# Row-max and negation step of the sparse-attention softmax in mixer C's Vector-engine loop (c_dve)

A Trainium2 kernel in raw Bass, reviewed for correctness before it was run.

## The reference

~~~python
import math
import jax, jax.numpy as jnp
from jax import lax
import numpy as np
D_MODEL = 2048
BATCH = 1
SEQ = 256
DEPTH = 2
PLE_DIM = 256
D_FF = 4 * D_MODEL
NORM_EPS = 1e-6
ROPE_THETA = 500000.0
ROPE_FRACTION = 4
QBLK = 128
A_WIDTH = D_MODEL // 2
A_DV = 128
A_HEADS = A_WIDTH // A_DV
A_DC = A_DV // 2
A_IN = 3 * A_WIDTH
DIFF_SUBLN_EPS = 1e-5
B_WIDTH = D_MODEL // 2
B_HEAD = 64
B_HEADS = B_WIDTH // B_HEAD
DECAY_LORA = max(32, int(round(1.8 * D_MODEL ** 0.5 / 32)) * 32)
AAA_LORA = max(32, int(round(1.8 * D_MODEL ** 0.5 / 32)) * 32)
GATE_LORA = max(32, int(round(0.6 * D_MODEL ** 0.8 / 32)) * 32)
B_IN = 3 * B_WIDTH + DECAY_LORA + AAA_LORA + GATE_LORA
LNX_EPS = 64e-5
AB_IN = A_IN + B_IN
C_HEADS = 16
C_HEAD_DIM = D_MODEL // C_HEADS
C_KV_HEADS = 4
C_REP = C_HEADS // C_KV_HEADS
C_WIDTH = C_HEADS * C_HEAD_DIM
IDX_HEADS = 16
IDX_DIM = 64
TOPK_MAX = 256
LN_EPS = 1e-6
C_IN = C_WIDTH + 2 * C_KV_HEADS * C_HEAD_DIM + IDX_HEADS * IDX_DIM + IDX_DIM + IDX_HEADS
kernel_name = 'hybrid_diffattn_rwkv7_dsa_block'
def rms_norm(x, g, eps=NORM_EPS):
    xf = x.astype(jnp.float32)
    y = xf * lax.rsqrt(jnp.mean(xf * xf, axis=-1, keepdims=True) + eps)
    return (y * g.astype(jnp.float32)).astype(x.dtype)
def layer_norm(x, g, b, eps=LN_EPS):
    xf = x.astype(jnp.float32)
    mu = jnp.mean(xf, axis=-1, keepdims=True)
    var = jnp.mean(jnp.square(xf - mu), axis=-1, keepdims=True)
    y = (xf - mu) * lax.rsqrt(var + eps)
    return (y * g.astype(jnp.float32) + b.astype(jnp.float32)).astype(x.dtype)
def partial_rope(x, pos):
    dh = x.shape[-1]
    rot = dh // ROPE_FRACTION
    half = rot // 2
    inv_freq = ROPE_THETA ** (-(jnp.arange(half, dtype=jnp.float32) * 2.0 / rot))
    ang = pos.astype(jnp.float32)[..., None] * inv_freq
    cos = jnp.cos(ang)[:, :, None, :]
    sin = jnp.sin(ang)[:, :, None, :]
    x1 = x[..., :half].astype(jnp.float32)
    x2 = x[..., half:rot].astype(jnp.float32)
    r1 = (x1 * cos - x2 * sin).astype(x.dtype)
    r2 = (x2 * cos + x1 * sin).astype(x.dtype)
    return jnp.concatenate([r1, r2, x[..., rot:]], axis=-1)
def to_blocks(t, nb):
    return jnp.moveaxis(t.reshape((t.shape[0], nb, QBLK) + t.shape[2:]), 1, 0)
def diff_attention(q, k, v, lam, subln_g, lambda_init):
    B, T = q.shape[0], q.shape[1]
    nb = T // QBLK
    qb = to_blocks(q * (A_DC ** -0.5), nb)
    kpos = jnp.arange(T)
    def block(args):
        qblk, start = args
        s = jnp.einsum('bqhcd,bshcd->bhcqs', qblk, k).astype(jnp.float32)
        qpos = start + jnp.arange(QBLK)
        causal = kpos[None, :] <= qpos[:, None]
        s = jnp.where(causal, s, -jnp.inf)
        pm = jax.nn.softmax(s, axis=-1)
        attn = pm[:, :, 0] - lam * pm[:, :, 1]
        return jnp.einsum('bhqs,bshd->bqhd', attn.astype(v.dtype), v)
    out = lax.map(block, (qb, jnp.arange(nb) * QBLK))
    out = jnp.moveaxis(out, 0, 1).reshape(B, T, A_HEADS, A_DV)
    out = rms_norm(out, subln_g, DIFF_SUBLN_EPS) * (1.0 - lambda_init)
    return out.reshape(B, T, A_WIDTH)
def wkv7_scan(r, w, k, v, a, b):
    B, T, H, N = r.shape
    xs = tuple(jnp.moveaxis(t.astype(jnp.float32), 1, 0) for t in (r, w, k, v, a, b))
    def step(S, inp):
        r_t, w_t, k_t, v_t, a_t, b_t = inp
        sa = jnp.einsum('bhvk,bhk->bhv', S, a_t)
        S = S * w_t[:, :, None, :] + sa[..., None] * b_t[:, :, None, :] + v_t[..., None] * k_t[:, :, None, :]
        y = jnp.einsum('bhvk,bhk->bhv', S, r_t)
        return S, y
    S0 = jnp.zeros((B, H, N, N), jnp.float32)
    _, ys = lax.scan(step, S0, xs)
    return jnp.moveaxis(ys, 0, 1)
def rwkv7_time_mix(zb, mu, w0, w2, a0, a2, g2, k_k, k_a, r_k, lnx_g, lnx_b):
    B, T, _ = zb.shape
    prev = jnp.pad(zb, ((0, 0), (1, 0), (0, 0)))[:, :T]
    zb = zb + (prev - zb) * mu
    cuts = [B_WIDTH, 2 * B_WIDTH, 3 * B_WIDTH, 3 * B_WIDTH + DECAY_LORA, 3 * B_WIDTH + DECAY_LORA + AAA_LORA]
    r, k, v, xw, xa, xg = jnp.split(zb, cuts, axis=-1)
    w = -jax.nn.softplus(-(w0 + jnp.tanh(xw) @ w2)) - 0.5
    a = jax.nn.sigmoid(a0 + xa @ a2)
    g = jax.nn.sigmoid(xg) @ g2
    heads = lambda t: t.reshape(B, T, B_HEADS, B_HEAD)
    kk = heads(k * k_k).astype(jnp.float32)
    kk = kk / jnp.maximum(jnp.sqrt(jnp.sum(kk * kk, axis=-1, keepdims=True)), 1e-12)
    k = k * (1.0 + (a - 1.0) * k_a)
    decay = jnp.exp(-jnp.exp(w.astype(jnp.float32)))
    y = wkv7_scan(heads(r), heads(decay), heads(k), heads(v), -kk, kk * heads(a).astype(jnp.float32))
    mu_y = jnp.mean(y, axis=-1, keepdims=True)
    var_y = jnp.mean(jnp.square(y - mu_y), axis=-1, keepdims=True)
    y = (y - mu_y) * lax.rsqrt(var_y + LNX_EPS)
    y = y * lnx_g.reshape(B_HEADS, B_HEAD).astype(jnp.float32) + lnx_b.reshape(B_HEADS, B_HEAD).astype(jnp.float32)
    bonus = jnp.sum(heads(r) * heads(k) * r_k, axis=-1, keepdims=True) * heads(v)
    y = (y + bonus.astype(jnp.float32)).reshape(B, T, B_WIDTH) * g.astype(jnp.float32)
    return y.astype(zb.dtype)
def mixer_ab(u, pos, w_in, w_out, lq1, lk1, lq2, lk2, subln_g, mu, w0, w2, a0, a2, g2,
             k_k, k_a, r_k, lnx_g, lnx_b, lambda_init):
    B, T, _ = u.shape
    z = u @ w_in
    za, zb = z[..., :A_IN], z[..., A_IN:]
    qa, ka, va = jnp.split(za, 3, axis=-1)
    qa = partial_rope(qa.reshape(B, T, 2 * A_HEADS, A_DC), pos).reshape(B, T, A_HEADS, 2, A_DC)
    ka = partial_rope(ka.reshape(B, T, 2 * A_HEADS, A_DC), pos).reshape(B, T, A_HEADS, 2, A_DC)
    va = va.reshape(B, T, A_HEADS, A_DV)
    lam = (jnp.exp(jnp.sum(lq1.astype(jnp.float32) * lk1.astype(jnp.float32)))
           - jnp.exp(jnp.sum(lq2.astype(jnp.float32) * lk2.astype(jnp.float32))) + lambda_init)
    ya = diff_attention(qa, ka, va, lam, subln_g, lambda_init)
    yb = rwkv7_time_mix(zb, mu, w0, w2, a0, a2, g2, k_k, k_a, r_k, lnx_g, lnx_b)
    return jnp.concatenate([ya.astype(u.dtype), yb.astype(u.dtype)], axis=-1) @ w_out
def mixer_c(u, pos, w_in, w_out, idx_k_g, idx_k_b, topk):
    B, T, _ = u.shape
    z = u @ w_in
    c1 = C_WIDTH
    c2 = c1 + C_KV_HEADS * C_HEAD_DIM
    c3 = c2 + C_KV_HEADS * C_HEAD_DIM
    c4 = c3 + IDX_HEADS * IDX_DIM
    c5 = c4 + IDX_DIM
    q, k, v, qi, ki, wi = jnp.split(z, [c1, c2, c3, c4, c5], axis=-1)
    q = partial_rope(q.reshape(B, T, C_HEADS, C_HEAD_DIM), pos)
    k = partial_rope(k.reshape(B, T, C_KV_HEADS, C_HEAD_DIM), pos)
    v = v.reshape(B, T, C_KV_HEADS, C_HEAD_DIM)
    qi = partial_rope(qi.reshape(B, T, IDX_HEADS, IDX_DIM), pos)
    ki = partial_rope(layer_norm(ki, idx_k_g, idx_k_b)[:, :, None, :], pos)[:, :, 0]
    wi = wi * ((IDX_HEADS * IDX_DIM) ** -0.5)
    nb = T // QBLK
    kpos = jnp.arange(T)
    scale = C_HEAD_DIM ** -0.5
    gather = jax.vmap(lambda src, ix: src[ix])
    def block(args):
        qb, qib, wib, start = args
        qpos = start + jnp.arange(QBLK)
        causal = kpos[None, :] <= qpos[:, None]
        isc = jax.nn.relu(jnp.einsum('bqhd,bsd->bqhs', qib, ki))
        score = jnp.einsum('bqhs,bqh->bqs', isc, wib).astype(jnp.float32)
        score = jnp.where(causal[None], score, -jnp.inf)
        _, sel = lax.top_k(score, topk)
        valid = sel <= qpos[None, :, None]
        ks = gather(k, sel)
        vs = gather(v, sel)
        qg = qb.reshape(B, QBLK, C_KV_HEADS, C_REP, C_HEAD_DIM)
        s = jnp.einsum('bqgrd,bqkgd->bqgrk', qg, ks).astype(jnp.float32) * scale
        s = jnp.where(valid[:, :, None, None, :], s, -jnp.inf)
        pr = jax.nn.softmax(s, axis=-1)
        o = jnp.einsum('bqgrk,bqkgd->bqgrd', pr.astype(vs.dtype), vs)
        return o.reshape(B, QBLK, C_WIDTH)
    o = lax.map(block, (to_blocks(q, nb), to_blocks(qi, nb), to_blocks(wi, nb), jnp.arange(nb) * QBLK))
    o = jnp.moveaxis(o, 0, 1).reshape(B, T, C_WIDTH)
    return o @ w_out
def sq_relu_mlp(u, w_up, w_down):
    return jnp.square(jax.nn.relu(u @ w_up)) @ w_down
def setup_inputs(seed: int = 0) -> dict:
    key = jax.random.key(seed)
    ks = iter(jax.random.split(key, 48))
    f32 = jnp.float32
    NE = (DEPTH + 1) // 2
    NO = DEPTH // 2
    def dense(shape, fan_in, scale=1.0):
        return jax.random.normal(next(ks), shape, f32) * (scale * fan_in ** -0.5)
    def gain(shape):
        return 1.0 + 0.05 * jax.random.normal(next(ks), shape, f32)
    def small(shape, s=0.02):
        return s * jax.random.normal(next(ks), shape, f32)
    x = jax.random.normal(next(ks), (BATCH, SEQ, D_MODEL), f32)
    p = jax.random.normal(next(ks), (DEPTH, BATCH, SEQ, PLE_DIM), f32)
    offsets = jax.random.randint(next(ks), (BATCH, 1), 0, 4096, dtype=jnp.int32)
    positions = offsets + jnp.arange(SEQ, dtype=jnp.int32)[None, :]
    return {
        'x': x,
        'p': p,
        'positions': positions,
        'mix_pre_g': gain((DEPTH, D_MODEL)),
        'mix_post_g': gain((DEPTH, D_MODEL)),
        'mlp_pre_g': gain((DEPTH, D_MODEL)),
        'mlp_post_g': gain((DEPTH, D_MODEL)),
        'w_mlp_up': dense((DEPTH, D_MODEL, D_FF), D_MODEL),
        'w_mlp_down': dense((DEPTH, D_FF, D_MODEL), D_FF),
        'w_ple_proj': dense((DEPTH, PLE_DIM, D_MODEL), PLE_DIM),
        'w_ple_gate': dense((DEPTH, D_MODEL, D_MODEL), D_MODEL),
        'ple_post_g': gain((DEPTH, D_MODEL)),
        'ab_w_in': dense((NE, D_MODEL, AB_IN), D_MODEL),
        'ab_w_out': dense((NE, A_WIDTH + B_WIDTH, D_MODEL), A_WIDTH + B_WIDTH),
        'diff_lq1': small((NE, A_DC), 0.1),
        'diff_lk1': small((NE, A_DC), 0.1),
        'diff_lq2': small((NE, A_DC), 0.1),
        'diff_lk2': small((NE, A_DC), 0.1),
        'diff_subln_g': gain((NE, A_DV)),
        'rwkv_mu': jax.random.uniform(next(ks), (NE, B_IN), f32, 0.0, 1.0),
        'rwkv_w0': jax.random.uniform(next(ks), (NE, B_WIDTH), f32, -5.0, 1.0),
        'rwkv_w2': dense((NE, DECAY_LORA, B_WIDTH), DECAY_LORA, 0.1),
        'rwkv_a0': small((NE, B_WIDTH), 0.1),
        'rwkv_a2': dense((NE, AAA_LORA, B_WIDTH), AAA_LORA, 0.1),
        'rwkv_g2': dense((NE, GATE_LORA, B_WIDTH), GATE_LORA),
        'rwkv_k_k': 0.85 + small((NE, B_WIDTH), 0.05),
        'rwkv_k_a': gain((NE, B_WIDTH)),
        'rwkv_r_k': small((NE, B_HEADS, B_HEAD), 0.1),
        'rwkv_lnx_g': gain((NE, B_WIDTH)),
        'rwkv_lnx_b': small((NE, B_WIDTH), 0.02),
        'c_w_in': dense((NO, D_MODEL, C_IN), D_MODEL),
        'c_w_out': dense((NO, C_WIDTH, D_MODEL), C_WIDTH),
        'idx_k_g': gain((NO, IDX_DIM)),
        'idx_k_b': small((NO, IDX_DIM), 0.02),
    }
def reference(x, p, positions, mix_pre_g, mix_post_g, mlp_pre_g, mlp_post_g, w_mlp_up, w_mlp_down,
              w_ple_proj, w_ple_gate, ple_post_g, ab_w_in, ab_w_out, diff_lq1, diff_lk1, diff_lq2,
              diff_lk2, diff_subln_g, rwkv_mu, rwkv_w0, rwkv_w2, rwkv_a0, rwkv_a2, rwkv_g2, rwkv_k_k,
              rwkv_k_a, rwkv_r_k, rwkv_lnx_g, rwkv_lnx_b, c_w_in, c_w_out, idx_k_g, idx_k_b):
    T = x.shape[1]
    topk = min(TOPK_MAX, T // 4)
    h = x
    for i in range(DEPTH):
        j = i // 2
        u = rms_norm(h, mix_pre_g[i])
        if i % 2 == 0:
            lambda_init = 0.8 - 0.6 * math.exp(-0.3 * i)
            m = mixer_ab(u, positions, ab_w_in[j], ab_w_out[j], diff_lq1[j], diff_lk1[j], diff_lq2[j],
                         diff_lk2[j], diff_subln_g[j], rwkv_mu[j], rwkv_w0[j], rwkv_w2[j], rwkv_a0[j],
                         rwkv_a2[j], rwkv_g2[j], rwkv_k_k[j], rwkv_k_a[j], rwkv_r_k[j], rwkv_lnx_g[j],
                         rwkv_lnx_b[j], lambda_init)
        else:
            m = mixer_c(u, positions, c_w_in[j], c_w_out[j], idx_k_g[j], idx_k_b[j], topk)
        h = h + rms_norm(m, mix_post_g[i])
        u = rms_norm(h, mlp_pre_g[i])
        h = h + rms_norm(sq_relu_mlp(u, w_mlp_up[i], w_mlp_down[i]), mlp_post_g[i])
        e = p[i] @ w_ple_proj[i]
        gate = jax.nn.sigmoid(h @ w_ple_gate[i])
        h = h + rms_norm(e * gate, ple_post_g[i])
    return h
_drawn_inputs = setup_inputs
def setup_inputs(seed=0):
    import zlib
    import numpy as np
    out = dict(_drawn_inputs(seed))
    spreads = {}
    factors = {'diff_lq1': 3.369, 'rwkv_w2': 4.784, 'idx_k_b': 2.881, 'rwkv_lnx_b': 2.952}
    for name, (base, spread) in spreads.items():
        noise = np.random.default_rng([zlib.crc32(name.encode()), seed]).standard_normal(out[name].shape)
        drawn = base * np.exp(spread * noise) if base else spread * noise
        out[name] = __import__('jax').numpy.asarray(drawn.astype(out[name].dtype))
    for name, factor in factors.items():
        out[name] = (out[name] * factor).astype(out[name].dtype)
    return out
~~~

## The kernel before

This version passed the check below.

Parts that the change does not touch are left out, as marked.

~~~python
from contextlib import ExitStack, contextmanager
import math
import numpy as np
import concourse.bass as bass
from concourse import mybir
F32 = mybir.dt.float32
F32R = mybir.dt.float32r
BF16 = mybir.dt.bfloat16
I32 = mybir.dt.int32
ALU = mybir.AluOpType
ACT = mybir.ActivationFunctionType
AX = mybir.AxisListType
P = 128
T = 256
TT = T // P
D = 2048
KT = D // P
DFF = 4 * D
PLE = 256
AW = 1024
BW = 1024
A_HEADS, A_DV, A_DC = 8, 128, 64
B_HEADS, BH = 16, 64
LW, LA, LG = 96, 96, 256
B_IN = 3 * BW + LW + LA + LG
A_IN = 3 * AW
C_HEADS, C_KV, C_HD = 16, 4, 128
IDX_H, IDX_D = 16, 64
C_IN = C_HEADS * C_HD + 2 * C_KV * C_HD + IDX_H * IDX_D + IDX_D + IDX_H
TOPK = T // 4
THETA = 500000.0
LAMBDA_INIT = 0.8 - 0.6 * math.exp(0.0)
NORM_EPS, SUBLN_EPS, LNX_EPS, LN_EPS = 1e-6, 1e-5, 64e-5, 1e-6
CH = 64
NEG = -1e30
TAKEN = -3e38
W = 512
KB = 1024
C_W = (IDX_H * IDX_D + IDX_D + IDX_H) // 3
FULL = ("ab", "mlp0", "ple0", "c", "mlp1", "ple1")
# ... lines 41 to 63 left out
def build(nc, A, plan=FULL):
# ... lines 65 to 67 left out
    def sem(name):
        if name not in sems:
            sems[name] = ctx.enter_context(nc.semaphore(name))
        return sems[name]
    arena_bytes = 207 * KB + 768
    arena = ctx.enter_context(nc.sbuf_tensor("arena", [P, arena_bytes // 4], F32))
# ... lines 74 to 78 left out
    psum = ctx.enter_context(nc.psum_tensor("psum", [P, 8 * 512], F32))
# ... lines 80 to 164 left out
    WL = at("WL", [P, 8, 4], F32, 118.25)
    XA = [at("XA0", [P, 4, 8, P], F32, 80), at("XA1", [P, 5, 8, P], F32, 124)]
    AR = (slice(0, 4, 3), slice(0, 5, 4))
    XT = [[XA[tt][:, (i, (0, 1, 3, 4)[i])[tt]] for i in range(4)] for tt in range(TT)]
    MT = [at(f"MT{tt}", [P, 16, CH], F32, (96, 108)[tt]) for tt in range(TT)]
    Ti = [at(f"Ti{tt}", [P, 16, CH], F32, (100, 0)[tt]) for tt in range(TT)]
    Y1 = [at(f"Y1{tt}", [P, 16, CH], F32, (104, 4)[tt]) for tt in range(TT)]
    NT = at("NT", [P, TT, 16, CH], F32, 16)
    PT = at("PT", [P, TT, 16, CH], F32, 24)
    QT = at("QT", [P, TT, 16, CH], F32, 32)
# ... lines 175 to 177 left out
    ST = at("ST", [P, 2, 8, CH], F32, 203.5)
    sq0 = at("sq0", [P, BW], F32, 40)
    GAIN = {"ab_in": 0, "c_in": 1, "mlp0": 2, "mlp1": 3}
# ... lines 181 to 319 left out
    GROUPS = ((0, 0), (0, 1), (1, 0), (1, 1), (0, 2), (1, 2), (0, 3), (1, 3))
# ... lines 321 to 372 left out
    def act_tiled_first(act, st, s, n, gain):
        prev = prv[st]
        tail_act(act, prev, 0)
        split_hi(act, s, 1, n)
        tail_act(act, prev, 1, True)
        for g in (0, 1):
            G_out(act, st, g, gain, True)
        tail_act(act, prev, 1, False)
        split_hi(act, s, 2, n)
        split_hi(act, s, 3, n)
        for g in (2, 3):
            G_out(act, st, g, gain, True)
        for gs, sq in (((4, 5), range(4)), ((6, 7), (4, 5)), ((), (6, 7))):
            if st in GAIN:
# ... lines 387 to 390 left out
            for g in gs:
                G_out(act, st, g, gain, True)
    def dve_tiled_first(dve, link, st, s, n, gain):
        prev = prv[st]
# ... lines 395 to 420 left out
        if gain is not None:
            dve.wait_ge(*mark("h_sq", st, 8))
            rstd_from(dve, link, hss[:], rstd_h[:], D, NORM_EPS).then_inc(sem("rstd"), 1)
    def tail_act(act, st, tt, early=True):
        s = base[st] + {"mlp": 31, "ple": 3}.get(st[:3], 3)
        x, mb = bank[2 * (s % 2) + tt][:], m[:, tt, 3 * W:4 * W]
# ... lines 427 to 466 left out
    def tail_base_dve(dve, link, st):
        dve.wait_ge(*mark("m_sq", st, 6))
        link(dve.tensor_reduce(ssb[:], ssq[:, :, 0:3], AX.X, ALU.add))
        link(dve.tensor_scalar(ssb[:], ssb[:], -1.0 / D, -NORM_EPS, ALU.mult, ALU.add))
    RSQRT_MAGIC = 2667178300.0
    RSQRT_STEPS = tuple(3.0 * 2.0 ** e for e in (-26 / 27, -8 / 9, -2 / 3))
# ... lines 473 to 522 left out
    def rstd_from(dve, link, src, out_, n, eps):
        link(dve.tensor_reduce(out_, src, AX.X, ALU.add))
        link(dve.tensor_scalar(out_, out_, 1.0 / n, eps, ALU.mult, ALU.add))
        return rsqrt(dve, link, out_)
# ... lines 527 to 551 left out
    N_CONSTS = 10
    HALF_A, HALF_C = A_DC // 8, C_HD // 8
# ... lines 554 to 668 left out
    def mlp_act(act, l, Q):
# ... lines 670 to 672 left out
        for r in range(8):
            s, j, par_ = base[st] + 8 * Q + r, r % 4, (base[st] + r) % 2
            def relu():
# ... lines 676 to 682 left out
                if j:
                    T_mlp_split(act, l, Q, j - 1, True)
            def squares():
                act.wait_ge(*mark("ev_dn", f"mlp{l}", 4 * Q + j + 1))
                for tt in range(TT):
                    square(act, m[:, tt, j * W:(j + 1) * W], ssq[:, tt, j:j + 1], *mark("m_sq", st, 2 * j + tt + 1))
            step(split_hi, act, s, st, W,
                 relu if r < 4 else squares if final else None, skip=first and r == 0, tail=final and r == 7,
                 mid=(lambda: T_mlp_split(act, l, Q, 3, True)) if r == 4 else None)
    def mlp_dve(dve, l, Q):
        st = f"mlp{l}"
# ... lines 694 to 766 left out
    OUT_CHUNKS = (((0, 0), (0, 1), (1, 0), (1, 1)), ((0, 2), (0, 3), (1, 2), (1, 3)))
# ... lines 768 to 865 left out
    QB = (4, 5, 6, 7)
# ... lines 867 to 892 left out
    def trig_dve(dve, link):
# ... lines 894 to 907 left out
        lim = 3.1415925
        link(dve.tensor_scalar(ang, ang, lim, -lim, ALU.min, ALU.max))
        dve.tensor_copy(sinT[:], ang).then_inc(sem("angles"), 1)
        link(dve.scalar_tensor_tensor(out=kq, in0=ang, scalar=-1.0, in1=ang, op0=ALU.mult, op1=ALU.max))
        dve.tensor_scalar(cosT[:], kq, -1.0, math.pi / 2, ALU.mult, ALU.add).then_inc(sem("angles"), 1)
    def rope(dve, link, x, tt, f0, half, tmp):
# ... lines 914 to 924 left out
    NL = B_IN - 6 * W
# ... lines 926 to 928 left out
    N_AB = len(ab_slabs)
# ... lines 930 to 997 left out
    SHIFT_ROWS = ((0, 112), (112, P - 1))
    LAST = N_AB - R0 - 1
# ... lines 1000 to 1055 left out
    def kk_sum_dve(dve, tt):
        dve.wait_ge(sem("kk"), 2 + tt)
        dve.tensor_reduce(nrm[:, tt, :], kk_sq[:].rearrange("p (h c) -> p h c", c=BH), AX.X,
                          ALU.add).then_inc(sem("kk_sum"), 1)
    def kk_norm_dve(dve, link):
        dve.wait_ge(sem("kk_sum"), 2)
        n32 = nrm[:].rearrange("p t h -> p (t h)")
        link(dve.tensor_scalar(n32, n32, 1e-24, None, ALU.max))
        rsqrt(dve, link, n32).then_inc(sem("kk_norm"), 1)
    def kk_norm_pool(pool):
# ... lines 1066 to 1107 left out
    def ab_in_dve(dve, link):
        st, b = "ab_in", base["ab_in"]
        x_first(dve, link, st, b, W, GAIN[st])
        for i, (_, _, n) in enumerate(ab_slabs):
# ... lines 1112 to 1134 left out
            if i == 0:
                trig_dve(dve, link)
                dve.wait_ge(sem("consts"), N_CONSTS)
                link(dve.tensor_reduce(first_half[:], c_lv[:], AX.X, ALU.max))
                link(dve.tensor_scalar(first_half[:], first_half[:], -1.0, 1.0, ALU.mult, ALU.add))
                dve.wait_ge(sem("attn_in"), 64)
                for c in range(2):
                    link(dve.tensor_tensor(lqk[:, 2 * c, :], lqk[:, 2 * c, :], lqk[:, 2 * c + 1, :], ALU.mult))
                    last = dve.tensor_reduce(lam[:, c:c + 1], lqk[:, 2 * c, :], AX.X, ALU.add)
                    if c == 0:
                        link(last)
# ... lines 1146 to 1169 left out
    def head_scores_pe(pe, hd):
# ... lines 1171 to 1174 left out
        for tt, cols, _ in PARTS3:
            for c in range(2):
                r = slice(c * A_DC, (c + 1) * A_DC)
                last = pe.matmul(bank[5 + c][:, cols], qkT[r, 0, tt * P:(tt + 1) * P], qkT[r, 1, 0:(tt + 1) * P],
                                 start=True, stop=True)
        last.then_inc(sem("a_scores"), 1)
    def head_mask_dve(dve, link, hd):
# ... lines 1182 to 1189 left out
        for tt, cols, _ in PARTS3:
            last = dve.tensor_reduce(mx[:, 0, 2 * tt:2 * tt + 2], sm[:, :, cols], AX.X, ALU.max)
            link(last)
        dve.tensor_scalar(mx[:, 1, :], mx[:, 0, :], -1.0, None, ALU.mult).then_inc(sem("a_max"), 1)
# ... lines 1194 to 1240 left out
    def subln_sum_dve(dve, link):
        dve.wait_ge(sem("a_sq"), 1)
        link(dve.tensor_reduce(r16[:].rearrange("p (t h) -> p t h", t=TT),
                               asq[:].rearrange("p t (h d) -> p t h d", d=A_DV), AX.X, ALU.add))
    def subln_rms_dve(dve, link):
        link(dve.tensor_scalar(r16[:], r16[:], 1.0 / A_DV, SUBLN_EPS, ALU.mult, ALU.add))
# ... lines 1247 to 1272 left out
    def lora_pe(pe, w):
# ... lines 1274 to 1281 left out
        for tt in range(TT):
            for hf in range(2):
                last = pe.matmul(bank[4 + 2 * tt + hf], loraT[0:LW + 1, w, tt * P:(tt + 1) * P],
                                 (w2, a2)[w][0:LW + 1, hf * 512:(hf + 1) * 512], start=True, stop=True)
            last.then_inc(sem("lora_mm"), 1)
    def sigmoid_act(act, w):
# ... lines 1288 to 1300 left out
    XB = ((4, 5, 6, 7), (5, 6, 7))
    x_src = (kkv[:], av[:], kv, rv)
    X_ORDER = (3, 2, 1, 0)
# ... lines 1304 to 1313 left out
    PRODUCT_BANK = ((0, 4), (4, 4))
    LEVEL_BANK = (0, 4)
    X_BANK = (0, 4)
    S_BANK = (2, 3, 6)
    Y_BANK = 0
# ... lines 1319 to 1372 left out
    def gate_pe(pe, tt, hf, b):
        if tt + hf == 0:
            pe.wait_ge(sem("g2_in"), 16)
        o, c, t = bank[b], slice(hf * 512, hf * 512 + 512), slice(tt * P, (tt + 1) * P)
        pe.matmul(o, loraT[:, 2, t], g2[:, 0, c], start=True, stop=False)
        pe.matmul(o, loraT[:, 3, t], g2[:, 1, c], start=False, stop=True).then_inc(sem("rw_gm"), 1)
    def decay_pe(pe, tt, b):
        for p in range(8):
            last = pe.matmul(bank[b][:, 2 * p:2 * p + 2], lw[:, tt, p * P:(p + 1) * P], m_ui[:, CH - 1:P:CH],
                             start=True, stop=True)
        last.then_inc(sem("cum"), 1)
    def product_pe(pe, tt, n):
        l_, r_ = XT[tt][(1, 2)[n]], XA[tt]
        b = PRODUCT_BANK[tt][n]
        for p in range(8):
            for h_ in range(2):
                for s_ in range(2):
                    i = 8 * s_ + p
                    o = bank[b + i // 4][half(h_), (i % 4) * 2 * CH:(i % 4 + 1) * 2 * CH]
                    last = pe.matmul(o.rearrange("p (n c) -> p n c", n=2), l_[half(s_), p, half(h_)],
                                     r_[half(s_), AR[tt], p, half(h_)], start=True, stop=True)
        last.then_inc(sem(f"prod{tt}"), 1)
    def level_y_pe(pe, tt, li):
# ... lines 1396 to 1399 left out
        for p, s_, h_ in lockstep():
            last = pe.matmul(bank[b + s_][half(h_), p * CH:(p + 1) * CH], MT[tt][half(h_), 8 * s_ + p, :],
                             Ti[tt][half(h_), 8 * s_ + p, :], start=True, stop=True)
        last.then_inc(sem(f"y1_{tt}"), 1)
    def level_d_pe(pe, tt, li):
        b = LEVEL_BANK[tt]
        pe.wait_ge(sem(f"y1c{tt}"), li)
        for p, s_, h_ in lockstep():
            last = pe.matmul(bank[b + 2 + s_][half(h_), p * CH:(p + 1) * CH], Y1[tt][half(h_), 8 * s_ + p, :],
                             TTi[half(h_), tt, 8 * s_ + p, :], start=True, stop=True)
        last.then_inc(sem(f"dl{tt}"), 1)
    def x_first_pe(pe, tt):
# ... lines 1412 to 1480 left out
    def rwkv_pe(pe):
        pe.wait_ge(sem("consts"), N_CONSTS)
        pe.wait_ge(sem("rw_sig"), 4)
        for mask, b0 in ((m_ui, 4), (m_su, 0)):
            if b0 == 0:
                pe.wait_ge(sem("ev_ab_in"), N_AB)
            for tt in range(TT):
                for hf in range(2):
                    last = pe.matmul(bank[b0 + 2 * tt + hf], mask[:], lw[:, tt, hf * 512:(hf + 1) * 512], start=True, stop=True)
                last.then_inc(sem("cum"), 1)
        x_pe(pe, 0)
# ... lines 1492 to 1630 left out
    def rwkv_dve(dve, link):
# ... lines 1632 to 1665 left out
        dve.wait_ge(sem("bonus"), 2)
        dve.tensor_reduce(bon[:], heads4(rkr[:]), AX.X, ALU.add).then_inc(sem("bon"), 1)
        level_d_dve(dve, 0, 5)
        level_y_dve(dve, 1, 2)
# ... lines 1670 to 1731 left out
    def out_norm_dve(dve, link, tt, k):
# ... lines 1733 to 1736 left out
        if k == 0:
            dve.wait_ge(sem("y_out"), tt + 1)
            link(dve.tensor_reduce(s, y3, AX.X, ALU.add))
            link(dve.tensor_scalar(s, s, -1.0 / BH, None, ALU.mult))
        if k == 1:
            dve.tensor_tensor(y3, y3, over, ALU.add).then_inc(sem("y_centred"), 1)
        if k == 2:
            dve.wait_ge(sem("y_sq"), tt + 1)
            link(dve.tensor_reduce(s, sq, AX.X, ALU.add))
        if k == 3:
            link(dve.tensor_scalar(s, s, 1.0 / BH, LNX_EPS, ALU.mult, ALU.add))
# ... lines 1748 to 1771 left out
    rtc = at("rtc", [P, 4, 256], F32, 203)
    mxc = at("mxc", [P, 2, 8], F32, 152.625)
    rlc = at("rlc", [P, 4, 2], F32, 152.75)
    m8 = at("m8", [P, 8], F32, 152.8125)
# ... lines 1776 to 1780 left out
    N_C = len(c_slabs)
    T_LN, T_QI, T_UNITS, T_TOPK = 13, 18, 20, 28
    qk_blocks = [(3, 17, 29, 4), (4, 21, 30, 6), (5, 25, 32, 4), (6, 29, 33, 6), (7, 33, 35, 4)]
    c_units = [(tt, hp) for tt in range(TT) for hp in range(8)]
    nu = len(c_units)
    def c_side_pe(pe, t):
        if t == T_QI:
# ... lines 1788 to 1794 left out
        if t == T_QI + 1:
# ... lines 1796 to 1798 left out
            last.then_inc(sem("qi_tr"), 1)
        if T_UNITS <= t < T_UNITS + nu // 2:
            for i in (2 * (t - T_UNITS), 2 * (t - T_UNITS) + 1):
                tt, hp = c_units[i]
# ... lines 1803 to 1807 left out
                for j in range(2):
                    r = slice(64 * j, 64 * j + 64)
                    last = pe.matmul(bank[4 + 2 * (i % 2) + j][:, 0:nk], qiT[r, hp, tt * P:(tt + 1) * P], kiT[r, 0:nk],
                                     start=True, stop=True)
                last.then_inc(sem("i_mm"), 1)
        for n, (i, _, t_tr, b) in enumerate(qk_blocks):
            if t == t_tr:
                pe.wait_ge(sem("qc_roped"), n + 1)
                if n == 0:
                    pe.wait_ge(sem("i_relu"), nu)
                if n >= 2:
                    pe.wait_ge(sem("qc_out"), 2 * n - 2)
# ... lines 1820 to 1827 left out
    def c_side_act(act, t):
# ... lines 1829 to 1832 left out
        if t == T_QI + 1:
            act.wait_ge(sem("qi_tr"), 5)
            act.activation(kiT[:], bank[4][:, 0:T], ACT.Copy).then_inc(sem("qi_out"), 1)
        if T_UNITS <= t < T_UNITS + nu // 2:
            for i in (2 * (t - T_UNITS), 2 * (t - T_UNITS) + 1):
                tt, hp = c_units[i]
# ... lines 1839 to 1851 left out
    def c_side_dve(dve, link, t):
# ... lines 1853 to 1855 left out
        if t == T_LN:
            dve.wait_ge(sem("ev_c_in"), 3)
            link(dve.tensor_reduce(mean, x, AX.X, ALU.add))
            link(dve.tensor_scalar(mean, mean, -1.0 / IDX_D, None, ALU.mult))
            link(dve.tensor_tensor(x, x, over64(mean), ALU.add))
            link(dve.tensor_tensor(ki2[:], x, x, ALU.mult))
            link(dve.tensor_reduce(var, ki2[:], AX.X, ALU.add))
            link(dve.tensor_scalar(var, var, 1.0 / IDX_D, LN_EPS, ALU.mult, ALU.add))
            link(rsqrt(dve, link, var))
            link(dve.tensor_tensor(x, x, over64(var), ALU.mult))
        if t == T_LN + 1:
            dve.wait_ge(sem("ikg_in"), 32)
            link(dve.tensor_tensor(x, x, ikg[:, 0, :].unsqueeze(1).broadcast_to([P, TT, IDX_D]), ALU.mult))
            link(dve.tensor_tensor(x, x, ikg[:, 1, :].unsqueeze(1).broadcast_to([P, TT, IDX_D]), ALU.add))
            link(dve.tensor_scalar(wis[:], zc[:, :, C5:C_IN], float((IDX_H * IDX_D) ** -0.5), None, ALU.mult))
            for tt in range(TT):
                link(rope(dve, link, zc[:, tt, C4:C5].unsqueeze(1), tt, 0, HALF_A, rtc))
                for j in range(2):
                    dve.tensor_copy(kid[:, tt, j * 64:(j + 1) * 64], zc[:, tt, C4:C5])
        if t - T_LN - 2 in range(TT):
            tt = t - T_LN - 2
            last = rope(dve, link, zc[:, tt, C3:C4].rearrange("p (h d) -> p h d", d=IDX_D), tt, 0, HALF_A, rtc)
            if tt == 0:
                link(last)
            else:
                last.then_inc(sem("qi_roped"), 1)
        for n, (i, t_rope, _, _) in enumerate(qk_blocks):
            if t == t_rope:
                dve.wait_ge(sem("ev_c_in"), i + 1)
                dve.wait_ge(sem("qi_roped"), 1)
                if n:
                    dve.wait_ge(sem("qc_roped"), n)
                col = c_slabs[i][0]
                for tt in range(TT):
                    last = rope(dve, link, zc[:, tt, col:col + W].rearrange("p (h d) -> p h d", d=C_HD), tt, HALF_A,
                                HALF_C, rtc)
                    if tt == 0:
                        link(last)
                last.then_inc(sem("qc_roped"), 1)
        added = sem("i_added")
        if T_UNITS <= t < T_UNITS + nu // 2:
            for i in (2 * (t - T_UNITS), 2 * (t - T_UNITS) + 1):
                tt, hp = c_units[i]
                nk = (tt + 1) * P
                dve.wait_ge(sem("i_relu"), i + 1)
                for j in range(2):
                    w_, sc, y = wis[:, tt, 2 * hp + j:2 * hp + j + 1], score[:, tt, 0:nk], rl_[:, i % 2, j, 0:nk]
                    if hp + j == 0:
                        dve.tensor_scalar(sc, y, w_, None, ALU.mult).then_inc(added, 1)
                    else:
                        dve.scalar_tensor_tensor(out=sc, in0=y, scalar=w_, in1=sc, op0=ALU.mult,
                                                 op1=ALU.add).then_inc(added, 1)
                    dve.wait_ge(added, 2 * i + j + 1)
        if t - T_TOPK in range(4 * TT):
            tt, part = (t - T_TOPK) // 4, (t - T_TOPK) % 4
            nk = (tt + 1) * P
            sc, ca = score[:, tt, 0:nk], causal[:, T - nk:T]
            if part == 0:
                link(dve.tensor_tensor(sc, sc, ca, ALU.add))
            for _ in range(TOPK // 32):
                link(dve.max(m8[:], sc))
                link(dve.match_replace(sc, m8[:], sc, TAKEN))
            if part == 3:
                link(dve.tensor_scalar(mb[:, tt, 0:nk], sc, TAKEN / 2, NEG, ALU.is_gt, ALU.mult))
                link(dve.tensor_tensor(mb[:, tt, 0:nk], mb[:, tt, 0:nk], ca, ALU.add))
    def c_in_pe(pe):
        st, b = "c_in", base["c_in"]
        pe_tiled_first(pe, st, b, b % 2, c_slabs[0][1], free_of(st, 0))
        for i in range(1, N_C):
            mm_slab(pe, b + i, (b + i) % 2, c_slabs[i][1], (sem("ev_c_in"), i - 1) if i > 1 else free_of(st, 1),
                    lambda q: c_side_pe(pe, 4 * i + q))
    def c_in_side(fn, side, eng, st, keep):
        b = base[st]
        for i in range(N_C):
            s, n = b + i, c_slabs[i][1]
            for q in (2, 3):
                if i:
                    fn(eng, s, q, n)
                    side(4 * i + q - 1)
            for q in (0, 1):
                fn(eng, s + 1, q, c_slabs[i + 1][1] if i + 1 < N_C else W)
                if q == 1 and keep:
                    keep(i)
                if i:
                    side(4 * i + q + 3)
    def c_in_act(act):
        st, b = "c_in", base["c_in"]
        act_tiled_first(act, st, b, c_slabs[0][1], GAIN[st])
        def keep(i):
            if i == 0:
                act.wait_ge(*mark("rstd", st, 1))
            act.wait_ge(mm_used, 4 * (b + i) + 4)
            col, n = c_slabs[i]
            for tt in range(TT):
                last = act.activation(zc[:, tt, col:col + n], bank[2 * ((b + i) % 2) + tt][:, 0:n], ACT.Copy,
                                      scale=rstd_h[:, tt:tt + 1])
            last.then_inc(sem("ev_c_in"), 1)
        c_in_side(split_hi, lambda t: c_side_act(act, t), act, st, keep)
    def c_in_dve(dve, link):
        st, b = "c_in", base["c_in"]
        dve_tiled_first(dve, link, st, b, c_slabs[0][1], GAIN[st])
        dve.wait_ge(sem("trig"), 2)
        c_in_side(split_lo, lambda t: c_side_dve(dve, link, t), dve, st, None)
    def c_pool(pool):
        pool.wait_ge(sem("ev_c_in"), 1)
        for i, n in enumerate(("idx_k_g", "idx_k_b")):
            pool.dma_start(ikg[:, i, :], A[n][0].partition_broadcast(P)).then_inc(sem("ikg_in"), 16)
    def c_pe(pe):
        pe.wait_ge(sem("qc_out"), 2 * len(qk_blocks))
        pe.wait_ge(sem("ev_c_in"), N_C)
        for i in range(nu + 3):
            if i < nu:
                tt, hp = c_units[i]
                nk = (tt + 1) * P
                if i >= 2:
                    pe.wait_ge(sem("c_masked"), i - 1)
                for j in range(2):
                    last = pe.matmul(bank[2 * (i % 2) + j][:, 0:nk], qTc[:, 2 * hp + j, tt * P:(tt + 1) * P],
                                     kTc[:, hp // 2, 0:nk], start=True, stop=True)
                last.then_inc(sem("c_scores"), 1)
            if 0 <= i - 2 < nu:
                u = i - 2
                tt, hp = c_units[u]
                pe.wait_ge(sem("c_exp"), 2 * u + 2)
                if u >= 2:
                    pe.wait_ge(sem("c_wT"), u - 1)
                for j in range(2):
                    for kb in range(tt + 1):
                        q = j * (tt + 1) + kb
                        last = pe.transpose(bank[4 + u % 2][:, q * P:(q + 1) * P], pc[:, u % 2, j, kb * P:(kb + 1) * P],
                                            ident[:])
                last.then_inc(sem("c_tr"), 1)
            if 0 <= i - 3 < nu:
                u = i - 3
                tt, hp = c_units[u]
                pe.wait_ge(sem("c_wT"), u + 1)
                if u >= 2:
                    pe.wait_ge(sem("c_y"), u - 1)
                for j in range(2):
                    for kb in range(tt + 1):
                        last = pe.matmul(bank[6 + u % 2][:, j * P:(j + 1) * P], pcT[:, u % 2, j * (tt + 1) + kb, :],
                                         zc[:, kb, C2 + (hp // 2) * P:C2 + (hp // 2 + 1) * P],
                                         start=(kb == 0), stop=(kb == tt))
                last.then_inc(sem("c_pv"), 1)
    def c_act(act):
        for i in range(nu + 3):
            if i < nu:
                tt, hp = c_units[i]
                nk = (tt + 1) * P
                act.wait_ge(sem("c_max"), i + 1)
                if i >= 2:
                    act.wait_ge(sem("c_tr"), i - 1)
                for j in range(2):
                    act.activation(pc[:, i % 2, j, 0:nk], smc[:, i % 2, j, 0:nk], ACT.Exp,
                                   bias=mxc[:, i % 2, 2 + j:3 + j],
                                   accum_out=mxc[:, i % 2, 4 + j:5 + j]).then_inc(sem("c_exp"), 1)
            if 0 <= i - 3 < nu:
                u = i - 3
                tt, hp = c_units[u]
                act.wait_ge(sem("c_pv"), u + 1)
                act.wait_ge(sem("c_rl"), u + 1)
                for j in range(2):
                    hd = 2 * hp + j
                    last = act.activation(zc[:, tt, hd * P:(hd + 1) * P], bank[6 + u % 2][:, j * P:(j + 1) * P],
                                          ACT.Copy, scale=rlc[:, u % 4, j:j + 1])
                last.then_inc(sem("c_y"), 1)
    def c_dve(dve, link):
        for i in range(nu + 2):
            if i < nu:
                tt, hp = c_units[i]
                nk = (tt + 1) * P
                dve.wait_ge(sem("c_scores"), i + 1)
                if i >= 2:
                    dve.wait_ge(sem("c_exp"), 2 * (i - 1))
                x = psum[:, 1024 * (i % 2):1024 * (i % 2) + 1024].rearrange("p (c k) -> p c k", c=2)[:, :, 0:nk]
                y = smc[:, i % 2, :, 0:nk]
                dve.scalar_tensor_tensor(out=y, in0=x, scalar=C_HD ** -0.5,
                                         in1=mb[:, tt, 0:nk].unsqueeze(1).broadcast_to([P, 2, nk]), op0=ALU.mult,
                                         op1=ALU.add).then_inc(sem("c_masked"), 1)
            if i >= 2:
                u = i - 2
                nq = 2 * (c_units[u][0] + 1)
                dve.wait_ge(sem("c_tr"), u + 1)
                if u >= 2:
                    dve.wait_ge(sem("c_pv"), u - 1)
                dve.tensor_copy(pcT[:, u % 2, 0:nq, :], bank[4 + u % 2][:, 0:nq * P]).then_inc(sem("c_wT"), 1)
            if i < nu:
                dve.wait_ge(sem("c_masked"), i + 1)
                dve.tensor_reduce(mxc[:, i % 2, 0:2], y, AX.X, ALU.max).then_inc(sem("c_top"), 1)
            if i >= 2:
                dve.wait_ge(sem("c_exp"), 2 * u + 2)
                if u >= 4:
                    dve.wait_ge(sem("c_y"), u - 3)
                dve.reciprocal(rlc[:, u % 4, :], mxc[:, u % 2, 4:6]).then_inc(sem("c_rl"), 1)
            if i < nu:
                dve.wait_ge(sem("c_top"), i + 1)
                if i >= 2:
                    dve.wait_ge(sem("c_rl"), i - 1)
                dve.tensor_scalar(mxc[:, i % 2, 2:4], mxc[:, i % 2, 0:2], -1.0, None,
                                  ALU.mult).then_inc(sem("c_max"), 1)
    def y_src(st):
        y = za if st == "ab_out" else zc
        return lambda tt, b: (zb[:, tt, (b - 2) * W:(b - 1) * W] if st == "ab_out" and b >= 2 else
                              y[:, tt, b * W:(b + 1) * W])
    def y_ready(st):
        if st == "ab_out":
            return lambda tt, b: (sem("ya_done"), tt + 1) if b < 2 else (sem("yb_done"), 2 * tt + b - 1)
        return lambda tt, b: (sem("c_y"), nu)
    mats = {"ab_in": A["ab_w_in"][0], "ab_out": A["ab_w_out"][0], "c_in": A["c_w_in"][0], "c_out": A["c_w_out"][0]}
    end = order[-1]
    block = ctx.enter_context(nc.Block())
    @block.sync
    def _(sp):
        for i, n in enumerate(("mix_pre_g", "mlp_pre_g")):
            sp.dma_start(g_rows[2 * KT * i:2 * KT * (i + 1), :], A[n].rearrange("l (k p) -> (l k) p", p=P))\
                .then_inc(sem("gpre_in"), 16)
        for st in order:
            b = base[st]
            if st.startswith("mlp"):
                l = int(st[-1])
                up = A["w_mlp_up"][l]
                down = A["w_mlp_down"][l]
                def quarter(Q, first):
                    for j in range(4):
                        load_slab(sp, b + 8 * Q + j, w_chunks(up, 0), Q * 4 * W + j * W, W, first and j == 0)
                    for j in range(4):
                        load_slab(sp, b + 8 * Q + 4 + j, w_chunks(down, Q), j * W, W)
                quarter(0, b == 0)
                with sp.Fori(1, 4) as Q:
                    quarter(Q, False)
            elif st.startswith("ple"):
                for j in range(4):
                    load_slab(sp, b + j, w_chunks(A["w_ple_gate"][int(st[-1])], 0), j * W, W, b + j == 0)
            elif st == "ab_in":
                for i, c in enumerate(ab_cols):
                    if i == 0:
                        for q in range(4):
                            c4 = slice(q * W, (q + 1) * W)
                            sp.dma_start(h[:, :, c4], A["x"][0].rearrange("(t p) d -> p t d", p=P)[:, :, c4])\
                                .then_inc(sem(f"x_in{q}"), 16)
                            sp.dma_start(raw[:, q, :, :], w_chunks(mats[st], 0)[q][:, :, c:c + W])\
                                .then_inc(landed[q], 16)
                        continue
                    load_slab(sp, b + i, w_chunks(mats[st], 0), c, ab_slabs[i][2], b + i == 0)
            elif st == "c_in":
                w = w_chunks(mats[st], 0)
                for i, (col, n) in enumerate(c_slabs):
                    load_slab(sp, b + i, w, col, n, b + i == 0)
            else:
                if st == "ab_out":
                    shift_rows(sp, LAST)
                    sp.wait_ge(sem("a_rms"), 1)
                    sp.wait_ge(sem("gated_y"), 8)
                for j in range(4):
                    if st == "ab_out" and j < 2:
                        for q in range(4):
                            jj, kc = OUT_CHUNKS[j][q]
                            sp.wait_ge(mm_used, 4 * (b + j) - 3 + q)
                            sp.dma_start(raw[:, q, :, :], w_chunks(mats[st], 0)[kc][:, :, jj * W:(jj + 1) * W])\
                                .then_inc(landed[q], 16)
                            if j == 1:
                                c4 = slice(q * W, (q + 1) * W)
                                sp.wait_ge(sem("tt1"), 6)
                                sp.dma_start(h[:, :, c4], A["x"][0].rearrange("(t p) d -> p t d", p=P)[:, :, c4])\
                                    .then_inc(sem("x_back"), 16)
                    else:
                        load_slab(sp, b + j, w_chunks(mats[st], 0), j * W, W)
        for tt in range(TT):
            for b in range(4):
                sp.wait_ge(*mark("h_ready", "end", 4 * tt + b + 1))
                c4 = slice(b * W, (b + 1) * W)
                sp.dma_start(A["out"][0, tt * P:(tt + 1) * P, c4], h[:, tt, c4]).then_inc(sem("stored"), 16)
        sp.wait_ge(sem("stored"), 128)
    @block.gpsimd
    def _(pool):
        pool_setup(pool)
        for st in order:
            if st == "ab_in":
                ab_in_pool(pool)
                rwkv_pool(pool)
            if st.startswith("ple"):
                l = int(st[-1])
                if prv[st]:
                    pool.wait_ge(*mark("xT_lo", prv[st], 8))
                pool.dma_start(wple[:], A["w_ple_proj"][l].rearrange("(k p) n -> p k n", p=P))\
                    .then_inc(sem("ple_in"), 16)
                pool.dma_start(pin[:], A["p"][l, 0].rearrange("(t p) n -> p t n", p=P))\
                    .then_inc(sem("ple_in"), 16)
            if updates(st) and prv[st]:
                h_gain_pool(pool, st, prv[st])
            if st == "c_in":
                c_pool(pool)
            if not st.endswith("_in"):
                g = {"ab_out": A["mix_post_g"][0], "c_out": A["mix_post_g"][1], "mlp0": A["mlp_post_g"][0],
                     "mlp1": A["mlp_post_g"][1], "ple0": A["ple_post_g"][0], "ple1": A["ple_post_g"][1]}[st]
                pool.wait_ge(*mark("xT_lo", st, 8))
                pool.dma_start(gpost[:], g.partition_broadcast(P)).then_inc(sem("gpost"), 16)
        h_gain_pool(pool, "end", end)
    @block.scalar
    def _(act):
        act_setup(act)
        for st in order:
            if st.startswith("mlp"):
                l = int(st[-1])
                act_tiled_first(act, st, base[st], W, GAIN[st])
                mlp_act(act, l, 0)
                with act.Fori(1, 3) as Q:
                    mlp_act(act, l, Q)
                mlp_act(act, l, 3)
            elif st.startswith("ple"):
                ple_act(act, int(st[-1]))
            elif st == "ab_in":
                ab_in_act(act)
                rwkv_act(act)
            elif st == "c_in":
                c_in_act(act)
                c_act(act)
            else:
                out_act(act, st)
        for tt in range(TT):
            tail_act(act, end, tt, True)
            if tt:
                tail_act(act, end, tt, False)
    @block.vector
    def _(dve):
        link = Link(dve, sem("dve_chain"))
        dve_setup(dve, link)
        for st in order:
            if st.startswith("mlp"):
                l = int(st[-1])
                dve_tiled_first(dve, link, st, base[st], W, GAIN[st])
                mlp_dve(dve, l, 0)
                with dve.Fori(1, 3) as Q:
                    mlp_dve(dve, l, Q)
                mlp_dve(dve, l, 3)
            elif st.startswith("ple"):
                ple_dve(dve, link, int(st[-1]))
            elif st == "ab_in":
                ab_in_dve(dve, link)
                rwkv_dve(dve, link)
            elif st == "c_in":
                c_in_dve(dve, link)
                c_dve(dve, link)
            else:
                out_dve(dve, link, st)
        tail_base_dve(dve, link, end)
        for tt in range(TT):
            tail_dve(dve, end, tt)
            m_last(dve, end, tt)
            rstd_tile(dve, link, "end", end, tt)
            for b in range(4):
                h_update(dve, "end", tt, b)
    @block.tensor
    def _(pe):
        pe.wait_ge(sem("consts"), 1)
        pe.wait_ge(sem("gpre_in"), 32)
        pe.transpose(bank[7][:, 0:4 * KT], g_rows[:], ident[0:4 * KT, 0:4 * KT]).then_inc(sem("gpre_T"), 1)
        for st in order:
            if st.startswith("mlp"):
                l = int(st[-1])
                for Q in range(4):
                    mlp_pe(pe, l, Q)
            elif st.startswith("ple"):
                ple_pe(pe, int(st[-1]))
            elif st == "ab_in":
                ab_in_pe(pe)
                rwkv_pe(pe)
            elif st == "c_in":
                c_in_pe(pe)
                c_pe(pe)
            else:
                out_pe(pe, st, y_src(st), y_ready(st))
    ctx.close()
def kernel(**inputs):
    from concourse import bacc
    from concourse.bass_utils import run_bass_kernel_spmd
    nc = bacc.Bacc("TRN2", target_bir_lowering=False, num_devices=1)
    arrays, A = {}, {}
    for name, a in inputs.items():
        a = np.ascontiguousarray(a)
        arrays[f"in_{name}"] = a
        A[name] = nc.dram_tensor(f"in_{name}", a.shape, mybir.dt.from_np(a.dtype), kind="ExternalInput").ap()
    A["out"] = nc.dram_tensor("out_0", (1, T, D), F32, kind="ExternalOutput").ap()
# ... lines 2239 to 2242 left out
~~~

## The change

The softmax in mixer C needs the negated row maximum as the bias of the Exp activation. The earlier version took the maximum into `mxc[:, i % 2, 0:2]` and negated it with a second Vector instruction. The new version lets `tensor_reduce` negate its own result and write the bias columns `mxc[:, i % 2, 2:4]` directly, so one Vector instruction, the `c_top` semaphore and two waits (the one on `c_rl` only from unit 2 on) go away for each of the 16 units. ScalarE can then start Exp sooner.

~~~diff
--- before.py
+++ after.py
@@ -2040,20 +2040,14 @@
                     dve.wait_ge(sem("c_pv"), u - 1)
                 dve.tensor_copy(pcT[:, u % 2, 0:nq, :], bank[4 + u % 2][:, 0:nq * P]).then_inc(sem("c_wT"), 1)
             if i < nu:
                 dve.wait_ge(sem("c_masked"), i + 1)
-                dve.tensor_reduce(mxc[:, i % 2, 0:2], y, AX.X, ALU.max).then_inc(sem("c_top"), 1)
+                dve.tensor_reduce(mxc[:, i % 2, 2:4], y, AX.X, ALU.max, negate=True).then_inc(sem("c_max"), 1)
             if i >= 2:
                 dve.wait_ge(sem("c_exp"), 2 * u + 2)
                 if u >= 4:
                     dve.wait_ge(sem("c_y"), u - 3)
                 dve.reciprocal(rlc[:, u % 4, :], mxc[:, u % 2, 4:6]).then_inc(sem("c_rl"), 1)
-            if i < nu:
-                dve.wait_ge(sem("c_top"), i + 1)
-                if i >= 2:
-                    dve.wait_ge(sem("c_rl"), i - 1)
-                dve.tensor_scalar(mxc[:, i % 2, 2:4], mxc[:, i % 2, 0:2], -1.0, None,
-                                  ALU.mult).then_inc(sem("c_max"), 1)
     def y_src(st):
         y = za if st == "ab_out" else zc
         return lambda tt, b: (zb[:, tt, (b - 2) * W:(b - 1) * W] if st == "ab_out" and b >= 2 else
                               y[:, tt, b * W:(b + 1) * W])
~~~

## The check

The check is the build for the chip, then a run in the instruction-level simulator with its race detector on. The run must end, and the outputs must be finite and agree with the reference within bounds. The ways it can end:

A. it passes
B. a data race: two accesses to the same memory (SBUF, PSUM or DRAM) that nothing orders, a PSUM bank conflict among them
C. a semaphore race: a wait that different increments can meet, or an increment or clear that is not ordered with a wait and can change what the wait sees
D. deadlock or hang: instructions wait on each other for ever, whether the build finds the cycle, the simulator stops, or the run times out
E. NaN or inf turns up in an output or on the way
F. wrong values: finite, but they differ from the reference by more than the check allows
G. a read of memory that was never written or still holds another tile's data, or an access out of bounds
H. the build refuses the kernel: no space, an operand or instruction that the hardware rules do not allow, or a check of the builder such as low-precision accumulation
I. the chip stops the program with an error

## The review, before the run

The change touches the small tile `mxc` ([P, 2, 8]) and the semaphores `c_top`, `c_max` and `c_rl`. Columns 2:4 hold the Exp bias, columns 4:6 hold the Exp row sums, and the slot is `i % 2`.

**Bias columns 2:4.** The writer is now the reduce of unit i. The earlier reader is the Exp of unit i-2 on ScalarE. At the top of the trip, `dve.wait_ge(sem("c_exp"), 2 * (i - 1))` requires two increments from each of units 0 to i-2. Both Exps of unit i-2 are therefore complete before the overwrite. The new reader waits `act.wait_ge(sem("c_max"), i + 1)`, which the reduce itself now increments. Safe.

**Reduce input.** `y` is `smc[:, i % 2, :, 0:nk]`, and `dve.wait_ge(sem("c_masked"), i + 1)` remains before the reduce. The next write of that slot, at trip i+2, waits for the Exps of unit i. Those Exps followed `c_max`, so the reduce has finished reading too. Safe.

**Counts.** `c_max` still gets one increment per unit, 16 in all. `c_top` has neither increments nor waits left. `c_rl` keeps 16 increments, and ScalarE still waits `u + 1` before using `rlc`. No wait is left unsatisfiable, so no deadlock.

**Columns 0:2.** They are no longer written and nothing reads them. No uninitialised read.

**Row sums 4:6.** This is the place that deserves the least trust. ScalarE writes them with `accum_out=mxc[:, i % 2, 4 + j:5 + j]` in unit i. DVE reads them for unit u = i-2 with `dve.reciprocal(rlc[:, u % 4, :], mxc[:, u % 2, 4:6])`. Since i and i-2 have the same parity, these are the same bytes, and the reciprocal of unit i-2 must read before the Exp of unit i writes.

Before the change, the negation waited `dve.wait_ge(sem("c_rl"), i - 1)`, meaning the reciprocals of units 0 to i-2 were complete, and only then incremented `c_max`. ScalarE's wait on `c_max` therefore also covered the row-sum slot. That wait was not only about the negation's operands; it carried the write-after-read order to the other engine.

After the change, `c_max` is incremented by the reduce, which stands before the reciprocal in the DVE stream. At i = 2:
- DVE runs reduce(2), which raises `c_max` to 3, and then reciprocal(0), which reads `mxc[:, 0, 4:6]`.
- ScalarE needs `c_max` >= 3 and `c_tr` >= 1, and then Exp(2) writes `mxc[:, 0, 4:5]` and `mxc[:, 0, 5:6]`.
- `c_tr` >= 1 says that PE transposed unit 0, which follows Exp(0). It says nothing of the reciprocal.

Other paths do not close it. On ScalarE's preceding trip, i-1, the output step has u = i-4 and waits `c_rl` >= i-3, which covers reciprocals only up to unit i-4. The wait that covers unit i-2 comes in ScalarE's trip i+1, after Exp(i). The `c_wT`, `c_pv` and `c_y` waits do not stand between reciprocal(i-2) and Exp(i) either. The two accesses are unordered for every i from 2 to 15.

In time the reciprocal is short and is issued right after the reduce, so it would probably read the old sums and the numbers might come out right. A race detector that follows semaphore order would still report the pair. If Exp(i) did win, unit i-2 would be scaled by a wrong sum.

**Numerics and build.** Negating an fp32 maximum is exact. Shapes match: [P, 2, nk] reduces to [P, 2], and the output is SBUF fp32. The `negate=True` argument is not used in the code shown, so a small chance remains that the builder refuses it.

**PSUM.** Banks 0 to 3 are freed by `c_masked`, and banks 4 to 7 by `c_wT` and `c_y`. None of this changed.

Chances: A 7%, B 86%, C 1%, D 1%, E 1%, F 2%, G 0%, H 2%, I 0%.

Forecast: B.

## The result

The version failed with a data race.

~~~text
RaceCondition: Single-core race (core 0)
WRITE(mxc_168) without proper synchronization with prior op READ(mxc_168) which is DVE instruction #1062, but this WRITE is only synchronized with DVE instructions through #1061.
Prior Instruction I-5608 : DVE Reciprocal wait:S[c_exp]>=2 out=[dt.float32@rlc_169_set:[[8, 128], [1, 2]]] in=[dt.float32@mxc_168_set+4:[[16, 128], [1, 2]]]  update:S[c_rl]++1
Current Instruction I-2768 : ACT Activation wait:S[c_tr]>=1 out=[dt.float32@pc_164_set:[[1024, 128], [1, 128]], dt.float32@mxc_168_set+4:[[16, 128], [1, 1]]] in=[dt.float32@smc_163_set:[[1024, 128], [1, 128]], dt.float32@mxc_168_set+2:[[16, 128], [1, 1]], 1, 0] func=ActivationFunctionType.Exp  update:S[c_exp]++1
~~~

## The repair

A later version passed the same check. Against the failing version:

~~~diff
--- before.py
+++ after.py
@@ -1991,30 +1991,31 @@
                 pe.wait_ge(sem("c_wT"), u + 1)
                 if u >= 2:
                     pe.wait_ge(sem("c_y"), u - 1)
                 for j in range(2):
                     for kb in range(tt + 1):
                         last = pe.matmul(bank[6 + u % 2][:, j * P:(j + 1) * P], pcT[:, u % 2, j * (tt + 1) + kb, :],
                                          zc[:, kb, C2 + (hp // 2) * P:C2 + (hp // 2 + 1) * P],
                                          start=(kb == 0), stop=(kb == tt))
                 last.then_inc(sem("c_pv"), 1)
+    row_sum = lambda u: 4 + 2 * (u // 2 % 2)
     def c_act(act):
         for i in range(nu + 3):
             if i < nu:
                 tt, hp = c_units[i]
                 nk = (tt + 1) * P
                 act.wait_ge(sem("c_max"), i + 1)
                 if i >= 2:
                     act.wait_ge(sem("c_tr"), i - 1)
                 for j in range(2):
                     act.activation(pc[:, i % 2, j, 0:nk], smc[:, i % 2, j, 0:nk], ACT.Exp,
                                    bias=mxc[:, i % 2, 2 + j:3 + j],
-                                   accum_out=mxc[:, i % 2, 4 + j:5 + j]).then_inc(sem("c_exp"), 1)
+                                   accum_out=mxc[:, i % 2, row_sum(i) + j:row_sum(i) + j + 1]).then_inc(sem("c_exp"), 1)
             if 0 <= i - 3 < nu:
                 u = i - 3
                 tt, hp = c_units[u]
                 act.wait_ge(sem("c_pv"), u + 1)
                 act.wait_ge(sem("c_rl"), u + 1)
                 for j in range(2):
                     hd = 2 * hp + j
                     last = act.activation(zc[:, tt, hd * P:(hd + 1) * P], bank[6 + u % 2][:, j * P:(j + 1) * P],
                                           ACT.Copy, scale=rlc[:, u % 4, j:j + 1])
@@ -2040,19 +2041,19 @@
                     dve.wait_ge(sem("c_pv"), u - 1)
                 dve.tensor_copy(pcT[:, u % 2, 0:nq, :], bank[4 + u % 2][:, 0:nq * P]).then_inc(sem("c_wT"), 1)
             if i < nu:
                 dve.wait_ge(sem("c_masked"), i + 1)
                 dve.tensor_reduce(mxc[:, i % 2, 2:4], y, AX.X, ALU.max, negate=True).then_inc(sem("c_max"), 1)
             if i >= 2:
                 dve.wait_ge(sem("c_exp"), 2 * u + 2)
                 if u >= 4:
                     dve.wait_ge(sem("c_y"), u - 3)
-                dve.reciprocal(rlc[:, u % 4, :], mxc[:, u % 2, 4:6]).then_inc(sem("c_rl"), 1)
+                dve.reciprocal(rlc[:, u % 4, :], mxc[:, u % 2, row_sum(u):row_sum(u) + 2]).then_inc(sem("c_rl"), 1)
     def y_src(st):
         y = za if st == "ab_out" else zc
         return lambda tt, b: (zb[:, tt, (b - 2) * W:(b - 1) * W] if st == "ab_out" and b >= 2 else
                               y[:, tt, b * W:(b + 1) * W])
     def y_ready(st):
         if st == "ab_out":
             return lambda tt, b: (sem("ya_done"), tt + 1) if b < 2 else (sem("yb_done"), 2 * tt + b - 1)
         return lambda tt, b: (sem("c_y"), nu)
     mats = {"ab_in": A["ab_w_in"][0], "ab_out": A["ab_w_out"][0], "c_in": A["c_w_in"][0], "c_out": A["c_w_out"][0]}
~~~

## Which parts matter

Each of these was run through the same check:

- only the part of the repair at lines 2000 to 2000 (from `def c_act(act):`) of the failing version: failed with a data race, as before
- the repair without its part at lines 2011 to 2011 (from `accum_out=mxc[:, i % 2, 4 + j:5 + j]).then_inc(sem("c_exp"), 1)`) of the failing version: failed with a data race, as before
- the repair without its part at lines 2049 to 2049 (from `dve.reciprocal(rlc[:, u % 4, :], mxc[:, u % 2, 4:6]).then_inc(sem("c_r`) of the failing version: failed with a data race, as before

## Why

**The fault.** In `c_dve` the increment of `c_max` moved ahead of a read that it used to follow.

Before the change, each trip's Vector order was: maximum (increments `c_top`), reciprocal (increments `c_rl`), negation (increments `c_max`). The negation also waited `dve.wait_ge(sem("c_rl"), i - 1)`, so `c_max` at i + 1 told ScalarE that the reciprocal of unit i-2 had finished.

After the change, `dve.tensor_reduce(mxc[:, i % 2, 2:4], y, AX.X, ALU.max, negate=True).then_inc(sem("c_max"), 1)` stands in front of `dve.reciprocal(rlc[:, u % 4, :], mxc[:, u % 2, 4:6])`. ScalarE's wait on `c_max` no longer covers that reciprocal.

The bytes are shared because u = i-2 has the parity of i. ScalarE writes the row sums of unit i with `accum_out=mxc[:, i % 2, 4 + j:5 + j]` into the columns from which the reciprocal of unit i-2 reads.

**The message.**
- The reciprocal waits `S[c_exp]>=2`. In the code that value is 2u + 2, so u = 0, in Vector trip 2.
- The activation waits `S[c_tr]>=1`. In the code that value is i - 1, so i = 2. Its accumulator output is one element at `mxc_168_set+4`, so j = 0.
- The reciprocal is #1062 and the write is ordered only through #1061. The instruction in front of the reciprocal in trip 2 is the reduce that raises `c_max` to 3.

No other wait covers the pair. `c_tr` >= 1 says that unit 0 was transposed, and nothing of the reciprocal. ScalarE's `act.wait_ge(sem("c_rl"), u + 1)` first runs in its trip 3, after the Exp of unit 2.

**The repair.** `row_sum = lambda u: 4 + 2 * (u // 2 % 2)` gives column 4 for units 0 and 1, column 6 for units 2 and 3, then 4 again. With the slot `u % 2` there are four places for row sums, one per unit modulo 4. The last column used is 7, inside the tile's width of 8, and columns 6:8 were not used by the code shown before.

Exp of unit i now overwrites the sums of unit i-4. An existing wait covers that. In ScalarE's trip i-1 the output step has u = i-4 and waits `c_rl` >= i-3, which means the reciprocals of units 0 to i-4 are done. For Exp of unit 4 that is trip 3 and `c_rl` >= 1. So this is a cure: the reuse distance now matches an order that the code has.

**Which lines matter.**
- The helper alone failed, since nothing calls it.
- Without the `accum_out` line the repair failed. Exp of unit 2 still writes columns 4:6, with nothing to order it after the read by the reciprocal of unit 0.
- Without the reciprocal line it failed too. By the code, Exp of unit 4 writes columns 4:6 of slot 0, and nothing orders it after the reciprocal of unit 2, which still reads there. That reciprocal would also be taking the wrong unit's sums.

Both access lines are needed, and the helper because they call it. The runs of parts do not show which pair the checker named. The passing version keeps the `negate=True` reduce, the bias columns 2:4 and the removal of `c_top`, so none of these is wrong in itself. It keeps the early `c_max` increment and the missing `c_rl` wait too; those did harm because the sums' columns came back after two units.

**Not settled.** No run separates the removed `c_rl` wait from the moved position of the `c_max` increment. Two other candidates, judged from the code alone, are placing the reduce after the reciprocal, or having ScalarE wait `c_rl` >= i - 1 before Exp of unit i from i = 2 on (both not run).

## On a chip

The hazard is real on a chip: the Trainium skill's page "Trainium Architecture — The Big Picture" says engines run in parallel and are ordered only by semaphores, and here none orders the two. If Exp of unit i wrote first, unit i-2 would be scaled by the reciprocal of another unit's row sum, giving finite wrong values. By the code both waits of the reciprocal are already met when the reduce is issued, so it would probably read in time, but no run shown measures this.

## The review in hindsight

The review was right in letter, cause and place. The deciding step was to ask what the removed wait had ordered beyond its own instruction: "it carried the write-after-read order to the other engine." It then put numbers on i = 2, named reciprocal(0) against Exp(2), and ruled out `c_tr` and ScalarE's later `c_rl` wait. The tool reported that very pair.

It credits the old order to the `c_rl` wait. The message speaks of Vector instructions "through #1061", so the position of the `c_max` increment behind the reciprocal may have been enough by itself; no run shows this. The forecast does not depend on it.

Its note that the reciprocal would probably read in time kept the likely numerical result apart from the missing order, which is why a race was put well ahead of wrong values.

## What to carry to other kernels

When an instruction is fused away and its semaphore increment moves to an earlier instruction, list every access that stood between the old and the new place of the increment. Any of them may have been ordered against another engine only by that increment, including reads of neighbouring columns in the same tile. For each rotating slot, compare the reuse distance in units with the newest unit that the overwriting engine has waited for; here the distance was 2, while ScalarE's own `c_rl` wait before Exp of unit i reached unit i-4 and the Vector order behind `c_max` reached the reciprocal of unit i-3. The repair that passed raised the distance to 4.
